# Stack of SSD, gated linear attention, MLP and attention layers

A Trainium2 kernel in raw Bass, and a series of changes to it. Each change is traced through the code, then its result is given.

The kernel runs one SSD and GLA mixer with an MLP, then a loop of LAYERS attention layers, over 256 tokens. Each weight product but that of gla_gk_w goes through quad: SyncE loads a weight tile into raw, ScalarE and VectorE split it into w_hi and w_lo, and TensorE adds three float32r products per k-tile into a pair of PSUM banks chosen by half. A block's banks are drained while the next block is already running, either through stage to a DRAM scratch (to_dram), into total (to_sum) or into hid. Other tiles are cut from one SBUF arena that the phases reuse in turn. Prog counts every engine's and DMA's semaphore increments, turns marks into waits (adding a per-trip gain inside loops), and pr.meet() has TensorE, ScalarE, VectorE and Pool wait for the pe, act, dve and pool counts, which leave DMA counts out.

## The inputs

The reference program's inputs, by name, type and shape:

~~~text
x: float32 [1, 256, 2048]
w_in: float32 [1, 2048, 20560]
ssd_conv_w: float32 [1, 4, 6144]
ssd_conv_b: float32 [1, 6144]
ssd_dt_bias: float32 [1, 64]
ssd_A_log: float32 [1, 64]
ssd_D: float32 [1, 64]
ssd_norm_w: float32 [1, 4096]
gla_gk_w: float32 [1, 16, 1024]
gla_gk_b: float32 [1, 1024]
gla_norm_w: float32 [1, 512]
w_ssd_branch: float32 [1, 4096, 2048]
w_gla_branch: float32 [1, 2048, 2048]
gate_bias: float32 [1, 2, 2048]
w_out: float32 [1, 2048, 2048]
ln1_g: float32 [1, 2048]
ln1_b: float32 [1, 2048]
w_up: float32 [1, 2048, 8192]
w_down: float32 [1, 8192, 2048]
ln2_g: float32 [1, 2048]
ln2_b: float32 [1, 2048]
norm_pre_2: float32 [2, 2048]
norm_post_2: float32 [2, 2048]
w_in_2: float32 [2, 2048, 5952]
a_q_norm_2: float32 [2, 128]
a_k_norm_2: float32 [2, 128]
b_q_norm_2: float32 [2, 512]
b_kv_norm_2: float32 [2, 256]
b_w_uq_2: float32 [2, 512, 768]
b_w_ukv_2: float32 [2, 256, 1024]
c_rpb_2: float32 [2, 4, 15, 31]
w_out_2: float32 [2, 2048, 2048]
~~~

## The kernel

This version passes the check below. Parts that the changes do not touch are left out, as marked.

~~~python
from contextlib import ExitStack, contextmanager
import numpy as np
import concourse.bass as bass
import concourse.mybir as mybir
F32 = mybir.dt.float32
F32R = mybir.dt.float32r
ALU = mybir.AluOpType
ACT = mybir.ActivationFunctionType
AX = mybir.AxisListType.X
ds = bass.ds
P = 128
S = 256
NT = S // P
D = 2048
KT = D // P
QK = 4
BLK = 512
RAW_RING = 4
SPLIT_RING = 2
SSD_IN = 2 * D
SSD_G, SSD_HG, SSD_P, SSD_N = 8, 8, 64, 128
SSD_H = SSD_G * SSD_HG
CONV_W = 4
CONV_T = 6
GLA_H, GLA_K, GLA_V, GLA_C, GLA_R = 4, 256, 512, 64, 16
FF = 4 * D
ALPHA = 2.0 ** 0.25
COL_Z = 0
COL_XBC = SSD_IN
COL_DT = COL_XBC + SSD_IN + 2 * SSD_G * SSD_N
COL_Q = COL_DT + SSD_H
COL_K = COL_Q + GLA_H * GLA_K
COL_V = COL_K + GLA_H * GLA_K
COL_G = COL_V + D
COL_GK = COL_G + D
COL_GATE = COL_GK + GLA_R
N_IN = COL_GATE + 2 * D
LAYERS = 2
HD = 128
A_H, A_KV, B_H, C_H = 8, 2, 4, 4
B_QL, B_KVL, B_ROPE = 512, 256, 64
GRID = 64
ROWS = S // GRID
WIN_R, WIN_C = 8, 16
UNIT_H = 4
# ... lines 46 to 58 left out
MASKED = -1.0e30
INPUTS = ["x", "w_in", "conv", "ssd_dt_bias", "ssd_A_log", "ssd_D", "ssd_norm_w", "gla_gk_w", "gla_gk_b",
# ... lines 61 to 63 left out
class Count:
    def __init__(self, prog, name, step=1):
        self.prog, self.name, self.step, self.n = prog, name, step, 0
        self.sem = prog.ctx.enter_context(prog.nc.semaphore(name))
    def up(self, instruction):
        instruction.then_inc(self.sem, self.step)
        self.n += self.step
        return self.now()
    def now(self, back=0):
        return Mark(self, self.n - back * self.step, tuple(self.prog.loops))
class Mark:
    def __init__(self, count, n, loops):
        self.count, self.n, self.loops = count, n, loops
class Loop:
    def __init__(self, prog, key, index, trips):
        self.key, self.index, self.trips = key, index, trips
        self.gain = prog.gains.get(key, {})
class Prog:
    def __init__(self, nc, ctx, gains):
        self.nc, self.ctx, self.gains, self.found = nc, ctx, gains, {}
        self.loops, self.counts, self.held, self.seen = [], {}, {}, {}
        self.n_loops = 0
        self.pe = self.count("pe")
        self.act = self.count("act")
        self.dve = self.count("dve")
        self.pool = self.count("pool")
    def count(self, name, step=1):
        self.counts[name] = Count(self, name, step)
        return self.counts[name]
    def wait(self, engine, *marks):
        for m in marks:
            if m is None:
                continue
            open_at = tuple(x for x in m.loops if x in self.loops)
            known = self.seen.get((engine, m.count.name))
            if m.loops == open_at and known and known[0] == m.loops and known[1] >= m.n:
                continue
            if m.loops == open_at:
                self.seen[engine, m.count.name] = (m.loops, m.n)
            value, index = m.n, None
            for loop in m.loops:
                gain = loop.gain.get(m.count.name, 0)
                if not gain:
                    continue
                if loop in self.loops:
                    term = loop.index * gain
                    index = term if index is None else index + term
                else:
                    value += (loop.trips - 1) * gain
            if index is None:
                if value > 0:
                    engine.wait_ge(m.count.sem, value)
            else:
                assert value > 0, m.count.name
                engine.wait_ge(m.count.sem, index + value)
    @contextmanager
    def loop(self, trips, apart=True):
        if apart:
            self.meet()
        key = self.n_loops
        self.n_loops += 1
        before = {k: c.n for k, c in self.counts.items()}
        self.seen = {}
        with self.nc.Fori(0, trips) as index:
            loop = Loop(self, key, index, trips)
            self.loops.append(loop)
            yield index
            if apart:
                self.meet()
            self.loops.pop()
        self.seen = {}
        self.found[key] = {}
        for k, c in self.counts.items():
            gain = c.n - before.get(k, 0)
            if gain:
                self.found[key][k] = gain
                c.n += (trips - 1) * gain
        if self.gains:
            assert self.found[key] == loop.gain, (key, self.found[key], loop.gain)
    def meet(self):
        nc = self.nc
        mine = [(nc.tensor, self.pe), (nc.scalar, self.act), (nc.vector, self.dve), (nc.gpsimd, self.pool)]
        for engine, _ in mine:
            for _, other in mine:
                self.wait(engine, other.now())
        self.held = {}
    def hold(self, what, *marks):
        self.held[what] = marks
    def free(self, engine, what):
        self.wait(engine, *self.held.get(what, ()))
    def T(self, f, *args, after=(), **kw):
        self.wait(self.nc.tensor, *after)
        return self.pe.up(f(*args, **kw))
    def A(self, f, *args, after=(), **kw):
        self.wait(self.nc.scalar, *after)
        return self.act.up(f(*args, **kw))
    def V(self, f, *args, after=(), **kw):
        self.wait(self.nc.vector, *after)
        return self.dve.up(f(*args, **kw))
    def G(self, f, *args, after=(), **kw):
        self.wait(self.nc.gpsimd, *after)
        return self.pool.up(f(*args, **kw))
def wide(ap, shape):
    return ap.to_broadcast(list(shape))
def emit(nc, ctx, gains, i, out, debug=None):
# ... lines 169 to 171 left out
    def sb(name, shape, dt=F32):
        return ctx.enter_context(nc.sbuf_tensor(name, shape, dt))
    def scratch(name, shape):
        kind = "ExternalOutput" if debug is not None and name in debug else "Internal"
        return nc.dram_tensor(name, shape, F32, kind=kind).ap()
    raw = sb("raw", [P, RAW_RING, QK, BLK])
    w_hi = sb("w_hi", [P, SPLIT_RING, QK, BLK], F32R)
    w_lo = sb("w_lo", [P, SPLIT_RING, QK, BLK], F32R)
    x_hi = sb("x_hi", [P, 2 * KT, S], F32R)
    x_lo = sb("x_lo", [P, 2 * KT, S], F32R)
    stage = sb("stage", [P, 2, NT, BLK])
    arena = sb("arena", [P, 14080])
    ident = sb("ident", [P, P])
    bank = [ctx.enter_context(nc.psum_tensor(f"bank{b}", [P, BLK], F32)) for b in range(8)]
    class Room:
        def __init__(self, at=0):
            self.at = at
        def __call__(self, *shape):
            n = int(np.prod(shape))
            a = arena[:, self.at:self.at + n]
            self.at += n
            assert self.at <= arena.shape[1], self.at
            if len(shape) == 2:
                a = a.rearrange("p (a b) -> p a b", a=shape[0])
            if len(shape) == 3:
                a = a.rearrange("p (a b c) -> p a b c", a=shape[0], b=shape[1])
            return a
# ... lines 199 to 203 left out
    skew = scratch("skew", [C_H * (2 * ROWS - 1), GRID, P])
    def rows(ap):
        return ap.rearrange("(t p) n -> p t n", p=P)
    s_raw = [pr.count(f"s_raw{n}", 16) for n in range(RAW_RING)]
    s_hi = pr.count("s_hi")
    s_lo = pr.count("s_lo")
    s_mm = pr.count("s_mm")
    s_dra = pr.count("s_dra")
    s_drv = pr.count("s_drv")
    s_st = [pr.count(f"s_st{n}", 16) for n in range(2)]
    d_in = pr.count("d_in", 16)
    d_late = pr.count("d_late", 16)
    d_out = pr.count("d_out", 16)
    at = {"quad": 0, "block": 0, "drain": None, "save": None, "turn": 0, "since": 0}
    def summed():
        return s_mm.now(at["since"])
    def load(to, source, *after, count=d_in):
        wait(act, *after)
        return count.up(act.dma_start(to, source))
    def store(to, source, *after):
        wait(act, *after)
        return d_out.up(act.dma_start(to, source))
    def quad(weight, x0, kts, n, banks, first, last):
        slot, half = at["quad"] % RAW_RING, at["quad"] % SPLIT_RING
        source = weight()
        wait(sp, s_lo.now(RAW_RING - 1))
        landed = s_raw[slot].up(sp.dma_start(raw[:, slot, 0:kts, 0:n], source))
        wait(act, landed, s_mm.now(SPLIT_RING - 1))
        hi = s_hi.up(act.activation(w_hi[:, half, 0:kts, 0:n], raw[:, slot, 0:kts, 0:n], ACT.Copy))
        wait(dve, hi)
        lo = s_lo.up(dve.tensor_tensor(w_lo[:, half, 0:kts, 0:n], raw[:, slot, 0:kts, 0:n],
                                       w_hi[:, half, 0:kts, 0:n].bitcast(F32), ALU.subtract))
        wait(pe, lo)
        for k in range(kts):
            for t in range(NT):
                tok = slice(t * P, t * P + P)
                a, b = first and k == 0, last and k == kts - 1
                o = bank[banks + t][:, 0:n]
                pe.matmul(o, x_hi[:, x0 + k, tok], w_lo[:, half, k, 0:n], start=a, stop=False)
                pe.matmul(o, x_hi[:, x0 + k, tok], w_hi[:, half, k, 0:n], start=False, stop=False)
                mm = pe.matmul(o, x_lo[:, x0 + k, tok], w_hi[:, half, k, 0:n], start=False, stop=b)
        s_mm.up(mm)
        at["quad"] += 1
    def drained(late=False):
        if at["drain"] is not None:
            at["save"] = at["drain"]()
            at["drain"] = None
        if not late:
            saved()
    def saved():
        if at["save"] is not None:
            at["save"]()
            at["save"] = None
    def block(weight, x0, kts, n, drain):
        half = at["block"] % 2
        wait(pe, s_drv.now())
        quads = max(1, kts // QK)
        for q in range(quads):
            quad(lambda: weight(q), x0 + q * QK, min(QK, kts), n, 2 * half, q == 0, q == quads - 1)
            if q == min(1, quads - 1):
                at["since"] = q + 1
                drained(late=True)
            elif q == 2:
                saved()
        saved()
        at["since"] = 0
        at["block"] += 1
        at["drain"] = lambda: drain(half, n)
    def weight_at(w, col, n):
        w = w.rearrange("(k p) n -> p k n", p=P)
        kts = min(QK, w.shape[1])
        def get(q):
            c = col
            if not isinstance(col, int):
                c = sp.snap(col)
            return w[:, q * kts:(q + 1) * kts, ds(c, n)]
        return get
    def segment(w, col, blocks, x0, drain, n=BLK):
        def one(j):
            block(weight_at(w, j * n + col, n), x0, KT, n, drain(j))
        def again(j):
            at["drain"] = lambda h=(at["block"] - 1) % 2: drain(j)(h, n)
        one(0)
        done = 1
        if blocks > 5:
            turns = (blocks - 1) // 2
            with pr.loop(turns, apart=False) as turn:
                again(turn * 2)
                one(turn * 2 + 1)
                one(turn * 2 + 2)
            again(2 * turns)
            done += 2 * turns
        for j in range(done, blocks):
            one(j)
    def to_dram(dest, col):
        def drain_of(j):
            def drain(half, n):
                wait(act, summed(), s_st[half].now())
                s_dra.up(act.activation(stage[:, half, 0, 0:n], bank[2 * half][:, 0:n], ACT.Copy))
                wait(dve, summed(), s_st[half].now(), s_dra.now())
                s_drv.up(dve.tensor_copy(stage[:, half, 1, 0:n], bank[2 * half + 1][:, 0:n]))
                full = s_drv.now()
                def save():
                    wait(act, full)
                    s_st[half].up(act.dma_start(rows(dest)[:, :, ds(j * BLK + col, n)], stage[:, half, :, 0:n]))
                return save
            return drain
        return drain_of
    def to_sum(total, add):
        def drain_of(j):
            def drain(half, n):
                wait(dve, summed())
                for t in range(NT):
                    to = total[:, t, j * BLK:j * BLK + n]
                    b = bank[2 * half + t][:, 0:n]
                    if add:
                        wait(dve, total_marks.get(j))
                        last = dve.tensor_tensor(to, b, to, ALU.add)
                    else:
                        last = dve.tensor_copy(to, b)
                total_marks[j] = s_drv.up(last)
            return drain
        return drain_of
    total_marks = {}
    TP = (6, 7)
    def transpose4(source, x0, t, *after, tiles=4):
        b = TP[at["turn"] % 2]
        at["turn"] += 1
        free(pe, b)
        wait(pe, *after)
        for k in range(tiles):
            last = pe.transpose(bank[b][:, k * P:(k + 1) * P], source[:, k * P:(k + 1) * P], ident[:, :])
        turned = pr.pe.up(last)
        full = bank[b][:, 0:tiles * P].rearrange("p (k n) -> p k n", k=tiles)
        hi, lo = x_hi[:, ds(x0, tiles), t * P:(t + 1) * P], x_lo[:, ds(x0, tiles), t * P:(t + 1) * P]
        free_set = s_mm.now()
        rounded = A(act.activation, hi, full, ACT.Copy, after=(turned, free_set))
        rest = V(dve.tensor_tensor, lo, full, hi.bitcast(F32), ALU.subtract, after=(rounded,))
        hold(b, rest)
        return rest
    def transpose_all(source, x0, *after):
        for t in range(NT):
            for k in range(0, KT, 4):
                last = transpose4(source[:, t, k * P:(k + 4) * P], x0 + k, t, *after)
        wait(pe, last)
    def row_of(w, n):
        return w.rearrange("(a n) -> a n", a=1).partition_broadcast(P) if len(w.shape) == 1 else w
    def inverse_root(to, sums, n, eps, *after):
        m = V(dve.tensor_scalar, to, sums, 1.0 / n, eps, ALU.mult, ALU.add, after=after)
        m = V(dve.reciprocal, to, to, after=(m,))
        return A(act.activation, to, to, ACT.Sqrt, after=(m,))
    def log1p_exp(to, x, e, u, *after):
        m = V(dve.scalar_tensor_tensor, e, x, -1.0, x, ALU.mult, ALU.max, after=after)
        m = A(act.activation, e, e, ACT.Exp, scale=-1.0, after=(m,))
        mu = V(dve.tensor_scalar, u, e, 1.0, None, ALU.add, after=(m,))
        ml = A(act.activation, to, u, ACT.Ln, after=(mu,))
        m = V(dve.scalar_tensor_tensor, e, u, -1.0, e, ALU.add, ALU.subtract, after=(mu,))
        m = V(dve.reciprocal, u, u, after=(m, ml))
        m = V(dve.tensor_tensor, e, e, u, ALU.mult, after=(m,))
        return V(dve.tensor_tensor, to, to, e, ALU.subtract, after=(m,))
    room = Room()
    xin = room(NT, D)
    loaded = load(ident[:, :], i["identity"])
    loaded = load(xin, rows(i["x"][0]))
    transpose_all(xin, 0, loaded)
    w_in = i["w_in"][0]
    def small(q):
        return w_in.rearrange("(k p) n -> p k n", p=P)[:, q * QK:(q + 1) * QK, ds(COL_DT, SSD_H)]
    block(small, 0, KT, SSD_H, to_dram(proj, COL_DT)(0))
    block(weight_at(w_in, COL_GK, GLA_R), 0, KT, GLA_R, to_dram(proj, COL_GK)(0))
    segment(w_in, COL_Z, (COL_DT - COL_Z) // BLK, 0, to_dram(proj, COL_Z))
    segment(w_in, COL_Q, (COL_GK - COL_Q) // BLK, 0, to_dram(proj, COL_Q))
    segment(w_in, COL_GATE, 2 * D // BLK, 0, to_dram(proj, COL_GATE))
    drained()
    if debug and "stop0" in debug:
        return finish(pr, out, xin, pr.pe.now())
    from_proj = lambda: wait(act, s_st[0].now(), s_st[1].now())
    from_proj()
    pr.meet()
    room = Room()
    TAB = 10
    tab = room(TAB, SSD_H)
    DT, AA, CS, EC, DW, DD = 0, 2, 4, 6, 8, 9
    tri = room(P)
    ones = room(P)
    t_a, t_b, t_c = room(NT, SSD_H), room(NT, SSD_H), room(NT, SSD_H)
    alog, bias = room(SSD_H), room(SSD_H)
    load(tri, i["causal"])
    load(t_a, rows(proj)[:, :, COL_DT:COL_DT + SSD_H])
    load(bias, row_of(i["ssd_dt_bias"][0], SSD_H))
    load(alog, row_of(i["ssd_A_log"][0], SSD_H))
    loaded = load(tab[:, DD, :], row_of(i["ssd_D"][0], SSD_H))
    m_ones = V(dve.memset, ones, 1.0)
    for t in range(NT):
        m = V(dve.tensor_tensor, t_a[:, t, :], t_a[:, t, :], bias, ALU.add, after=(loaded,))
    flat = lambda ap: ap.rearrange("p a b -> p (a b)")
    m = log1p_exp(flat(tab[:, DT:DT + 2, :]), flat(t_a), flat(t_b), flat(t_c), m)
    m = V(dve.scalar_tensor_tensor, flat(tab[:, DT:DT + 2, :]), flat(t_a), 0.0, flat(tab[:, DT:DT + 2, :]),
# ... lines 402 to 406 left out
    n2 = NT * SSD_H
    m = T(pe.matmul, bank[0][:, 0:n2], tri, flat(tab[:, AA:AA + 2, :]), start=True, stop=True, after=(m,))
    m2 = T(pe.matmul, bank[1][:, 0:n2], ones, flat(tab[:, AA:AA + 2, :]), start=True, stop=True, after=(m_ones,))
    mc = V(dve.tensor_copy, flat(tab[:, CS:CS + 2, :]), bank[0][:, 0:n2], after=(m2,))
    A(act.activation, flat(tab[:, EC:EC + 2, :]), flat(tab[:, CS:CS + 2, :]), ACT.Exp, after=(mc,))
# ... lines 412 to 414 left out
    CH = SSD_HG * SSD_P
    room_g = Room(room.at)
    gt = room_g(TAB, SSD_HG)
    xin = room_g(NT, CONV_T * P)
# ... lines 419 to 433 left out
    with pr.loop(SSD_G) as g:
# ... lines 435 to 481 left out
        HB = SSD_HG // 2
# ... lines 483 to 530 left out
    def branch_sum(w, parts):
        wait(dve, pr.act.now())
        for k in range(parts):
            segment(w[k * D:(k + 1) * D], 0, D // BLK, k * KT, to_sum(total, k > 0))
        drained()
    wait(pe, pr.dve.now())
    wait(dve, pr.act.now(), pr.pe.now(), pr.pool.now())
    branch_sum(i["w_ssd_branch"][0], 2)
    load(gate, rows(proj)[:, :, COL_GATE:COL_GATE + D], pr.pe.now(), pr.act.now(), pr.dve.now())
    loaded = load(grow, row_of(i["gate_bias"][0, 0], D))
    def gated_total(*after):
        for t in range(NT):
            m = V(dve.tensor_tensor, gate[:, t, :], gate[:, t, :], grow, ALU.add, after=after)
            m = A(act.activation, gate[:, t, :], gate[:, t, :], ACT.Sigmoid, after=(m,))
            m = V(dve.tensor_tensor, total[:, t, :], total[:, t, :], gate[:, t, :], ALU.mult,
                  after=(m, s_drv.now()))
        return m
    m = gated_total(loaded)
    stored = store(rows(gated), total, m)
    pr.meet()
    for e in (pe, act, dve):
        wait(e, stored)
    wait(act, stored)
    room = Room()
    low = room(NT, GLA_R)
    lowt = room(S)
    tri64, sum64, last64 = room(P), room(P), room(2)
    most, least = room(GLA_C), room(GLA_C)
    gnw = room(GLA_V)
    load(low, rows(proj)[:, :, COL_GK:COL_GK + GLA_R])
    load(tri64, i["causal64"])
    load(most, i["most64"])
    load(least, i["least64"])
    load(sum64, i["blocks64"])
    load(last64, i["columns64"])
# ... lines 566 to 578 left out
    o = room(NT, GLA_V)
    G(pool.memset, att, 0.0)
    with pr.loop(GLA_H) as h:
        pp = rows(proj)
        load(gkw[0:GLA_R, :], i["gla_gk_w"][0][:, ds(h * GLA_K, GLA_K)])
        load(gkw[GLA_R:GLA_R + 1, :], i["gla_gk_b"][:, ds(h * GLA_K, GLA_K)])
        load(q, pp[:, :, ds(h * GLA_K + COL_Q, GLA_K)])
        load(k, pp[:, :, ds(h * GLA_K + COL_K, GLA_K)])
        m_in = load(v, pp[:, :, ds(h * GLA_V + COL_V, GLA_V)])
        m_g = load(gg, pp[:, :, ds(h * GLA_V + COL_G, GLA_V)], count=d_late)
        for t in range(NT):
            m = T(pe.matmul, bank[0][:, t * GLA_K:(t + 1) * GLA_K], lowt[0:GLA_R + 1, t * P:(t + 1) * P],
                  gkw[0:GLA_R + 1, :], start=True, stop=True, after=(m_in,))
        m = V(dve.tensor_copy, flat(e1), bank[0][:, :], after=(m,))
        m = log1p_exp(flat(gk), flat(e1), flat(e2), flat(e3), m)
# ... lines 594 to 680 left out
    drained()
    def residual_norm(source, g_row, b_row, dest, *after):
        big = room_n(NT, D)
        grow, brow, mean, var = room_n(D), room_n(D), room_n(2, 1), room_n(2, 1)
# ... lines 685 to 701 left out
    transpose_all(total, 0, m)
    wait(dve, pr.pe.now(), stored)
    hid = Room(NT * D)(2, NT, BLK)
    m0 = V(dve.memset, total, 0.0)
    wait(dve, m0)
    with pr.loop(FF // D) as f:
        total_marks.clear()
        wait(dve, s_drv.now())
        def to_hidden(j):
            def drain(half, n):
                free(dve, ("hid", half))
                wait(dve, summed())
                for t in range(NT):
                    b = bank[2 * half + t][:, 0:n]
                    m1 = V(dve.tensor_scalar, hid[:, half, t, :], b, 0.0, None, ALU.max)
                    wait(dve, m1)
                    last = dve.tensor_tensor(hid[:, half, t, :], hid[:, half, t, :], b, ALU.mult)
                full = s_drv.up(last)
                for t in range(NT):
                    m = transpose4(hid[:, half, t, :], KT + 4 * j, t, full)
                hold(("hid", half), pr.pe.now())
            return drain
        for j in range(D // BLK):
            block(weight_at(i["w_up"][0], f * D + j * BLK, BLK), 0, KT, BLK, to_hidden(j))
        drained()
        def down(q, j):
            w = i["w_down"][0].rearrange("(f k p) n -> f p k n", p=P, k=KT)
            return w[ds(f_sp, 1), :, q * QK:(q + 1) * QK, j * BLK:(j + 1) * BLK].rearrange("a p k n -> (a p) k n")
        wait(pe, pr.dve.now())
        for j in range(D // BLK):
            f_sp = sp.snap(f)
            block(lambda q, j=j: down(q, j), KT, KT, BLK, to_sum(total, True)(j))
        drained()
        m_down = s_drv.now()
    room_n = Room(NT * D)
    m, stored = residual_norm(rows(residual), i["ln2_g"][0], i["ln2_b"][0], residual, m_down, stored)
    if debug and "stop1" in debug:
        return finish(pr, out, total, m)
    pr.meet()
    wait(act, stored)
    with pr.loop(LAYERS) as l:
        def row2(w, n):
            return w.rearrange("(a l) n -> a (l n)", a=1)[:, ds(l * n, n)].partition_broadcast(P)
        def weight2(w, row_tiles, col, n):
            w = w.rearrange("l (k p) n -> p (l k) n", p=P)
            kts = min(QK, row_tiles)
            def get(q):
                first = sp.snap(l * row_tiles + q * kts)
                c = col if isinstance(col, int) else sp.snap(col)
                return w[:, ds(first, kts), ds(c, n)]
            return get
        def segment2(w, blocks, drain):
            def one(j):
                block(weight2(w, KT, j * BLK, BLK), 0, KT, BLK, drain(j))
            for j in range(blocks):
                one(j)
        room = Room()
        xr, hn, grow, ssq = room(NT, D), room(NT, D), room(D), room(2, 1)
        load(xr, rows(residual))
        loaded = load(grow, row2(i["norm_pre_2"], D))
        for t in range(NT):
# ... lines 763 to 766 left out
        transpose_all(hn, 0, m)
        segment2(i["w_in_2"], N_IN2 // BLK, to_dram(proj2, 0))
        rest = N_IN2 % BLK
        block(weight2(i["w_in_2"], KT, N_IN2 - rest, rest), 0, KT, rest, to_dram(proj2, N_IN2 - rest)(0))
        drained()
        pr.meet()
        room = Room()
        DR = 2 * ROWS - 1
        DC = 2 * WIN_C - 1
        osum = room(NT, D)
        edge = room(P)
        m = V(dve.memset, edge, 0.0)
        rpb = i["c_rpb_2"].rearrange("l h a b -> (l h) a b")
        for hh in range(C_H):
            loaded = load(edge[hh * DR:(hh + 1) * DR, GRID - WIN_C:GRID - WIN_C + DC],
                          rpb[ds(l * C_H + hh, 1), WIN_R - ROWS:WIN_R - ROWS + DR, :].rearrange("a r c -> (a r) c"), m)
        skewed = store(skew, wide(edge[0:C_H * DR, :].unsqueeze(1), [C_H * DR, GRID, P]), loaded)
        cq, ckv = room(NT, B_QL), room(NT, B_KVL)
        gq, gkv, sq = room(B_QL), room(B_KVL), room(4, 1)
        junk = room(B_QL)
        wait(act, s_st[0].now(), s_st[1].now())
        load(cq, rows(proj2)[:, :, C2_CQ:C2_CQ + B_QL])
        load(ckv, rows(proj2)[:, :, C2_CKV:C2_CKV + B_KVL])
        load(gq, row2(i["b_q_norm_2"], B_QL))
        loaded = load(gkv, row2(i["b_kv_norm_2"], B_KVL))
        ma = None
        for n, (x, g, w, tiles) in enumerate(((cq, gq, B_QL, 4), (ckv, gkv, B_KVL, 2))):
            for t in range(NT):
                s = sq[:, 2 * n + t, :]
                ma = A(act.activation, junk[:, 0:w], x[:, t, :], ACT.Square, accum_out=s, after=(loaded, ma))
                m = inverse_root(s, s, w, 1e-6, ma)
                m = V(dve.scalar_tensor_tensor, x[:, t, :], x[:, t, :], s, g, ALU.mult, ALU.mult, after=(m,))
                m = transpose4(x[:, t, :], KT + 4 * n, t, m, tiles=tiles)
        wait(pe, m)
        for col, n in ((0, BLK), (BLK, B_H * (HD + B_ROPE) - BLK)):
            block(weight2(i["b_w_uq_2"], B_QL // P, col, n), KT, B_QL // P, n, to_dram(latent, col)(0))
        for col in (0, BLK):
            block(weight2(i["b_w_ukv_2"], B_KVL // P, col, BLK), KT + 4, B_KVL // P, BLK,
                  to_dram(latent, 2 * BLK + col)(0))
        drained()
        wait(act, s_st[0].now(), s_st[1].now())
        UW = UNIT_H * HD
        pr.meet()
        room = Room(NT * D)
        small = room(6, 8)
        work_at = room.at
        def rope(x, heads, n, cos, sin, tmp, *after):
            q4 = n // 4
            split = lambda a: a.rearrange("p h (b s e) -> p h b s e", b=2, s=2)
            xs, ts = split(x), split(tmp)
            ss = sin.rearrange("p (b s e) -> p b s e", b=2, s=2)
            for s in range(2):
                for hh in range(heads):
                    m = V(dve.tensor_tensor, ts[:, hh, :, s, :], xs[:, hh, :, 1 - s, :], ss[:, :, s, :], ALU.mult,
                          after=after)
            m2 = V(dve.tensor_tensor, x, x, wide(cos.unsqueeze(1), [P, heads, n]), ALU.mult, after=(m,))
            return V(dve.tensor_tensor, x, x, tmp, ALU.add, after=(m2,))
        def head_norm(x, n, g, stat, tmp, *after):
            m = V(dve.tensor_tensor, tmp, x, x, ALU.mult, after=after)
            m = V(dve.tensor_reduce, stat, tmp, AX, ALU.add, after=(m,))
            m = inverse_root(stat, stat, HD, 1e-6, m)
            m = V(dve.tensor_tensor, x, x, wide(stat.unsqueeze(2), [P, n, HD]), ALU.mult, after=(m,))
            return V(dve.tensor_tensor, x, x, wide(g.unsqueeze(1), [P, n, HD]), ALU.mult, after=(m,))
        def turn_heads(to, source, banks, width, *after):
            heads = to.shape[1]
            for hh in range(heads):
                b = bank[banks[hh // 2 % len(banks)]]
                for t in range(NT):
                    m = T(pe.transpose, b[0:width, (hh % 2) * S + t * P:(hh % 2) * S + (t + 1) * P],
                          source(hh, t), ident[:, :], after=after)
                if hh % 2 or hh == heads - 1:
                    n = hh % 2 + 1
                    m = A(act.activation, to[0:width, hh - n + 1:hh + 1, :],
                          b[0:width, 0:n * S].rearrange("p (h n) -> p h n", h=n), ACT.Copy, after=(m,))
            return m
        def attend(parts, value, probs, pt, scale, bias, out_col, gate, m_gate, *after):
            m_p = []
            for t in range(NT):
# ... lines 845 to 921 left out
        QW = HD + B_ROPE
# ... lines 923 to 927 left out
        gt2 = room(NT, UW)
        lat = rows(latent)
        load(q, lat[:, :, 0:B_H * QW])
        load(kv, lat[:, :, 2 * BLK:4 * BLK])
        load(kr, p2[:, :, C2_KR:C2_KR + B_ROPE])
        load(cos, rows(i["cos64"]))
        m_in = load(sin, rows(i["sin64"]))
        m_gate = load(gt2, p2[:, :, C2_BG:C2_BG + UW], count=d_late)
        m = m_in
        for t in range(NT):
            m = rope(q[:, t, :].rearrange("p (h n) -> p h n", n=QW)[:, :, HD:QW], B_H, B_ROPE, cos[:, t, :],
                     sin[:, t, :], tmp, m)
            m = rope(kr[:, t:t + 1, :], 1, B_ROPE, cos[:, t, :], sin[:, t, :], tmp[:, 0:1, :], m)
        turn_heads(qt, lambda h, t: q[:, t, h * QW:h * QW + HD], (0, 1), HD, m)
        turn_heads(kt_, lambda h, t: kv[:, t, h * 2 * HD:h * 2 * HD + HD], (2, 3), HD, m)
        turn_heads(qpe, lambda h, t: q[:, t, h * QW + HD:(h + 1) * QW], (4, 5), B_ROPE, m)
        m = turn_heads(kpe, lambda h, t: kr[:, t, :], (6,), B_ROPE, m)
        flat_q = q.rearrange("p t n -> p (t n)")
        attend([(lambda h: qt[:, h, :], lambda h: kt_[:, h, :]),
                (lambda h: qpe[0:B_ROPE, h, :], lambda h: kpe[0:B_ROPE, 0, :])],
               lambda h, kt: kv[:, kt, h * 2 * HD + HD:(h + 1) * 2 * HD],
               [probs_b(stage, t) for t in range(NT)], pt, QW ** -0.5, None, A_H * HD, gt2, m_gate, m)
        pr.meet()
        room = Room(work_at)
        q, k, v, gt2 = room(NT, UW), room(NT, UW), room(NT, UW), room(NT, UW)
        qt, kt_, pt = room(C_H, S), room(C_H, S), room(UNIT_H, S)
        bias, mask = room(NT, C_H * S), room(NT, S)
        for to, c in ((q, C2_Q), (k, C2_K), (v, C2_V)):
            load(to, p2[:, :, c:c + UW])
        wait(act, skewed)
        load(mask, rows(i["window"]))
        for r in range(ROWS):
            part = slice((r % 2) * GRID, (r % 2 + 1) * GRID)
            for hh in range(C_H):
                m_in = load(bias[part, r // 2, hh * S:(hh + 1) * S].rearrange("p (a b) -> p a b", a=ROWS),
                            bass.AP(skew.tensor, (hh * DR + ROWS - 1 - r) * GRID * P + GRID - 1,
                                    [[P - 1, GRID], [GRID * P, ROWS], [1, GRID]]))
        m_gate = load(gt2, p2[:, :, C2_G:C2_G + UW], count=d_late)
        for t in range(NT):
            bt = bias[:, t, :].rearrange("p (h n) -> p h n", h=C_H)
            mb = V(dve.tensor_tensor, bt, bt, wide(mask[:, t, :].unsqueeze(1), [P, C_H, S]), ALU.add, after=(m_in,))
        turn_heads(qt, lambda h, t: q[:, t, h * HD:(h + 1) * HD], (0, 1), HD, m_in)
        m = turn_heads(kt_, lambda h, t: k[:, t, h * HD:(h + 1) * HD], (2, 3), HD, m_in)
        attend([(lambda h: qt[:, h, :], lambda h: kt_[:, h, :])], lambda h, kt: v[:, kt, h * HD:(h + 1) * HD],
               [a.rearrange("p t n -> p (t n)").rearrange("p (h n) -> p h n", h=UNIT_H) for a in (q, k)],
               pt, HD ** -0.5, bias.rearrange("p t (h n) -> p t h n", h=C_H), (A_H + B_H) * HD, gt2, m_gate, m, mb)
# ... lines 974 to 977 left out
        wait(dve, pr.pe.now())
        segment2(i["w_out_2"], D // BLK, to_sum(total, False))
        drained()
        room = Room(NT * D)
        xr, grow, junk2, sq2 = room(NT, D), room(D), room(D), room(2, 1)
        load(xr, rows(residual), pr.pe.now(), pr.dve.now())
        loaded = load(grow, row2(i["norm_post_2"], D))
        wait(act, s_drv.now(), pr.dve.now())
        ma = None
        for t in range(NT):
            ma = A(act.activation, junk2, total[:, t, :], ACT.Square, accum_out=sq2[:, t, :], after=(ma,))
            m = inverse_root(sq2[:, t, :], sq2[:, t, :], D, 1e-6, ma)
            m = V(dve.scalar_tensor_tensor, total[:, t, :], total[:, t, :], sq2[:, t, :], grow, ALU.mult, ALU.mult,
                  after=(m, loaded))
            m = V(dve.tensor_tensor, total[:, t, :], total[:, t, :], xr[:, t, :], ALU.add, after=(m,))
        stored = store(rows(residual), total, m)
        wait(act, stored)
    return finish(pr, out, total, pr.dve.now())
def probs_b(stage, t):
    return stage[:, t, :, :].rearrange("p a n -> p (a n)").rearrange("p (h n) -> p h n", h=UNIT_H)
def finish(pr, out, value, *after):
    act = pr.nc.scalar
    pr.wait(act, *after)
    d_out = pr.counts["d_out"]
    d_out.up(act.dma_start(out[0].rearrange("(t p) n -> p t n", p=P), value))
    pr.wait(act, d_out.now(), pr.counts["s_st0"].now(), pr.counts["s_st1"].now())
    return pr.found
def constants():
    j, t = np.arange(P)[:, None], np.arange(P)[None, :]
    same = (j // GLA_C) == (t // GLA_C)
    most = np.where((j % GLA_C) <= np.arange(GLA_C)[None, :], np.finfo(np.float32).max, 0.0)
    c = {"most64": most, "least64": -most, "identity": j == t, "causal": j <= t, "causal64": (j <= t) & same, "blocks64": same,
         "columns64": (np.arange(P)[:, None] // GLA_C) == np.arange(2)[None, :]}
    tok = np.arange(S)
    for n, name in ((HD, "128"), (B_ROPE, "64")):
        half = n // 2
        freq = (np.float32(1.0) / (np.float32(10000.0) ** (np.arange(0, half, 2, dtype=np.float32) / np.float32(half)))).astype(np.float32)
        parts_c, parts_s = [], []
        for pos in (tok // GRID, tok % GRID):
            ang = pos.astype(np.float32)[:, None] * freq[None, :]
            parts_c += [np.cos(ang), np.cos(ang)]
            parts_s += [-np.sin(ang), np.sin(ang)]
        c["cos" + name], c["sin" + name] = np.concatenate(parts_c, 1), np.concatenate(parts_s, 1)
    col = tok % GRID
    first = np.clip(col - WIN_C // 2, 0, GRID - WIN_C)[:, None]
    c["window"] = np.where((col[None, :] >= first) & (col[None, :] < first + WIN_C), 0.0, MASKED)
    return {k: np.ascontiguousarray(v, dtype=np.float32) for k, v in c.items()}
def conv_layout(w, b):
    both = np.concatenate([w[0], b], axis=0)
    x, bc = both[:, :SSD_IN], both[:, SSD_IN:]
    x = x.reshape(CONV_W + 1, SSD_G, CONV_T - 2, P)
    bc = bc.reshape(CONV_W + 1, 2, SSD_G, P).transpose(0, 2, 1, 3)
    both = np.concatenate([x, bc], axis=2)
    return np.ascontiguousarray(both.transpose(1, 3, 2, 0).reshape(SSD_G, P, CONV_T * (CONV_W + 1)))
def build(nc, shapes, out_shape, debug=None):
    def one(nc, gains):
        i = {n: nc.dram_tensor(f"in_{n}", s, F32, kind="ExternalInput").ap() for n, s in shapes.items()}
        out = nc.dram_tensor("out", out_shape, F32, kind="ExternalOutput").ap()
        with ExitStack() as ctx:
            return emit(nc, ctx, gains, i, out, debug)
    return one
def kernel(**inputs):
    import concourse.bacc as bacc
    from concourse.bass_utils import run_bass_kernel_spmd
    arrays = {n: np.ascontiguousarray(a) for n, a in inputs.items() if n not in ("ssd_conv_w", "ssd_conv_b")}
    arrays["conv"] = conv_layout(np.asarray(inputs["ssd_conv_w"]), np.asarray(inputs["ssd_conv_b"]))
    arrays.update(constants())
# ... lines 1045 to 1052 left out
~~~

## The check

Each version is built for the chip and then run in the instruction-level simulator with its race detector on. The run must end, and the outputs must be finite and agree with the reference within bounds. A version can fail by a data race (a PSUM bank conflict among them), a semaphore race, a deadlock, NaN or inf, wrong values, a read of memory that it has not written, or a refusal by the build. The simulator fills memory that was never written with NaN and refuses most reads of bytes that still belong to an earlier tile.

## Change 1, to the kernel above

This one passes the check and is taken as given; a later change starts from it.

~~~diff
--- before.py
+++ after.py
@@ -302,11 +302,8 @@
                 s_dra.up(act.activation(stage[:, half, 0, 0:n], bank[2 * half][:, 0:n], ACT.Copy))
                 wait(dve, summed(), s_st[half].now(), s_dra.now())
                 s_drv.up(dve.tensor_copy(stage[:, half, 1, 0:n], bank[2 * half + 1][:, 0:n]))
-                full = s_drv.now()
-                def save():
-                    wait(act, full)
-                    s_st[half].up(act.dma_start(rows(dest)[:, :, ds(j * BLK + col, n)], stage[:, half, :, 0:n]))
-                return save
+                wait(pool, s_drv.now())
+                s_st[half].up(pool.dma_start(rows(dest)[:, :, ds(j * BLK + col, n)], stage[:, half, :, 0:n]))
             return drain
         return drain_of
     def to_sum(total, add):
~~~

## Change 2, to the kernel above

~~~diff
--- before.py
+++ after.py
@@ -262,10 +262,7 @@
             quad(lambda: weight(q), x0 + q * QK, min(QK, kts), n, 2 * half, q == 0, q == quads - 1)
             if q == min(1, quads - 1):
                 at["since"] = q + 1
-                drained(late=True)
-            elif q == 2:
-                saved()
-        saved()
+                drained()
         at["since"] = 0
         at["block"] += 1
         at["drain"] = lambda: drain(half, n)
~~~

Inside block, the drain and its save now run together after the second quad, or after the only one, instead of the save following later. Two things are to be checked: whether ScalarE's wait on s_drv can always be met by work queued ahead of the remaining quads, and whether every save is still issued once, with s_st gains matching in each pr.loop.

At `q == min(1, quads - 1)` ScalarE's queue holds the w_hi copies of quads 0 and 1, the drain's copy from the bank, then save's `wait(act, full)`. The mark full is VectorE's `tensor_copy` into stage. Ahead of it VectorE has, from this block, only the two w_lo subtractions, fed by w_hi copies already issued. Its own waits name s_dra, raised by the copy just ahead on ScalarE, `s_st[half]` from two blocks earlier, and `summed()`. With `at["since"]` at 2, `summed()` stops at the previous block's last quad. None of these needs quad 2, so the wait is always met. A block of one quad has q and `at["since"]` at 0 and 1, with the same order.

`drained()` stores the result of `at["drain"]()` in `at["save"]`, and `saved()` calls it and clears it at once; to_sum and to_hidden return None, which is skipped. In segment's loop each trip runs two drains, that of `again(turn * 2)` and that of `one(turn * 2 + 1)`, on opposite halves. Each s_st gains 16 per trip, and no save is pending across the loop's edge.

Verdict: it passes the check.

Result: the version passed the check.

## Change 3, on top of change 1

This one passes the check and is taken as given; a later change starts from it.

~~~diff
--- before.py
+++ after.py
@@ -214,15 +214,15 @@
     d_in = pr.count("d_in", 16)
     d_late = pr.count("d_late", 16)
     d_out = pr.count("d_out", 16)
-    at = {"quad": 0, "block": 0, "drain": None, "save": None, "turn": 0, "since": 0}
+    at = {"quad": 0, "block": 0, "drain": None, "turn": 0, "since": 0}
     def summed():
         return s_mm.now(at["since"])
     def load(to, source, *after, count=d_in):
-        wait(act, *after)
-        return count.up(act.dma_start(to, source))
+        wait(pool, *after)
+        return count.up(pool.dma_start(to, source))
     def store(to, source, *after):
-        wait(act, *after)
-        return d_out.up(act.dma_start(to, source))
+        wait(pool, *after)
+        return d_out.up(pool.dma_start(to, source))
     def quad(weight, x0, kts, n, banks, first, last):
         slot, half = at["quad"] % RAW_RING, at["quad"] % SPLIT_RING
         source = weight()
@@ -244,16 +244,10 @@
                 mm = pe.matmul(o, x_lo[:, x0 + k, tok], w_hi[:, half, k, 0:n], start=False, stop=b)
         s_mm.up(mm)
         at["quad"] += 1
-    def drained(late=False):
+    def drained():
         if at["drain"] is not None:
-            at["save"] = at["drain"]()
+            at["drain"]()
             at["drain"] = None
-        if not late:
-            saved()
-    def saved():
-        if at["save"] is not None:
-            at["save"]()
-            at["save"] = None
     def block(weight, x0, kts, n, drain):
         half = at["block"] % 2
         wait(pe, s_drv.now())
@@ -262,10 +256,7 @@
             quad(lambda: weight(q), x0 + q * QK, min(QK, kts), n, 2 * half, q == 0, q == quads - 1)
             if q == min(1, quads - 1):
                 at["since"] = q + 1
-                drained(late=True)
-            elif q == 2:
-                saved()
-        saved()
+                drained()
         at["since"] = 0
         at["block"] += 1
         at["drain"] = lambda: drain(half, n)
@@ -374,7 +365,7 @@
     drained()
     if debug and "stop0" in debug:
         return finish(pr, out, xin, pr.pe.now())
-    from_proj = lambda: wait(act, s_st[0].now(), s_st[1].now())
+    from_proj = lambda: wait(pool, s_st[0].now(), s_st[1].now())
     from_proj()
     pr.meet()
     room = Room()
@@ -547,7 +538,7 @@
     pr.meet()
     for e in (pe, act, dve):
         wait(e, stored)
-    wait(act, stored)
+    wait(pool, stored)
     room = Room()
     low = room(NT, GLA_R)
     lowt = room(S)
@@ -735,7 +726,7 @@
     if debug and "stop1" in debug:
         return finish(pr, out, total, m)
     pr.meet()
-    wait(act, stored)
+    wait(pool, stored)
     with pr.loop(LAYERS) as l:
         def row2(w, n):
             return w.rearrange("(a l) n -> a (l n)", a=1)[:, ds(l * n, n)].partition_broadcast(P)
@@ -781,7 +772,7 @@
         cq, ckv = room(NT, B_QL), room(NT, B_KVL)
         gq, gkv, sq = room(B_QL), room(B_KVL), room(4, 1)
         junk = room(B_QL)
-        wait(act, s_st[0].now(), s_st[1].now())
+        wait(pool, s_st[0].now(), s_st[1].now())
         load(cq, rows(proj2)[:, :, C2_CQ:C2_CQ + B_QL])
         load(ckv, rows(proj2)[:, :, C2_CKV:C2_CKV + B_KVL])
         load(gq, row2(i["b_q_norm_2"], B_QL))
@@ -801,7 +792,7 @@
             block(weight2(i["b_w_ukv_2"], B_KVL // P, col, BLK), KT + 4, B_KVL // P, BLK,
                   to_dram(latent, 2 * BLK + col)(0))
         drained()
-        wait(act, s_st[0].now(), s_st[1].now())
+        wait(pool, s_st[0].now(), s_st[1].now())
         UW = UNIT_H * HD
         pr.meet()
         room = Room(NT * D)
@@ -951,7 +942,7 @@
         bias, mask = room(NT, C_H * S), room(NT, S)
         for to, c in ((q, C2_Q), (k, C2_K), (v, C2_V)):
             load(to, p2[:, :, c:c + UW])
-        wait(act, skewed)
+        wait(pool, skewed)
         load(mask, rows(i["window"]))
         for r in range(ROWS):
             part = slice((r % 2) * GRID, (r % 2 + 1) * GRID)
@@ -988,16 +979,16 @@
                   after=(m, loaded))
             m = V(dve.tensor_tensor, total[:, t, :], total[:, t, :], xr[:, t, :], ALU.add, after=(m,))
         stored = store(rows(residual), total, m)
-        wait(act, stored)
+        wait(pool, stored)
     return finish(pr, out, total, pr.dve.now())
 def probs_b(stage, t):
     return stage[:, t, :, :].rearrange("p a n -> p (a n)").rearrange("p (h n) -> p h n", h=UNIT_H)
 def finish(pr, out, value, *after):
-    act = pr.nc.scalar
-    pr.wait(act, *after)
+    pool = pr.nc.gpsimd
+    pr.wait(pool, *after)
     d_out = pr.counts["d_out"]
-    d_out.up(act.dma_start(out[0].rearrange("(t p) n -> p t n", p=P), value))
-    pr.wait(act, d_out.now(), pr.counts["s_st0"].now(), pr.counts["s_st1"].now())
+    d_out.up(pool.dma_start(out[0].rearrange("(t p) n -> p t n", p=P), value))
+    pr.wait(pool, d_out.now(), pr.counts["s_st0"].now(), pr.counts["s_st1"].now())
     return pr.found
 def constants():
     j, t = np.arange(P)[:, None], np.arange(P)[None, :]
~~~

## Change 4, on top of change 2

~~~diff
--- before.py
+++ after.py
@@ -244,16 +244,10 @@
                 mm = pe.matmul(o, x_lo[:, x0 + k, tok], w_hi[:, half, k, 0:n], start=False, stop=b)
         s_mm.up(mm)
         at["quad"] += 1
-    def drained(late=False):
+    def drained():
         if at["drain"] is not None:
-            at["save"] = at["drain"]()
+            at["drain"]()
             at["drain"] = None
-        if not late:
-            saved()
-    def saved():
-        if at["save"] is not None:
-            at["save"]()
-            at["save"] = None
     def block(weight, x0, kts, n, drain):
         half = at["block"] % 2
         wait(pe, s_drv.now())
@@ -735,7 +729,7 @@
     if debug and "stop1" in debug:
         return finish(pr, out, total, m)
     pr.meet()
-    wait(act, stored)
+    wait(pool, stored)
     with pr.loop(LAYERS) as l:
         def row2(w, n):
             return w.rearrange("(a l) n -> a (l n)", a=1)[:, ds(l * n, n)].partition_broadcast(P)
~~~

The function saved and the at["save"] handling are removed, drained now calls at["drain"]() and ignores its result, and the wait for stored before the LAYERS loop moves from ScalarE to Pool. Two things are to be checked: whether the dma_start inside to_dram's save is issued for every block, and whether ScalarE's first load(xr, rows(residual)) is ordered after the store to residual.

In to_dram, drain fills stage and ends in `return save`; the `act.dma_start` into `rows(dest)` and its `s_st[half].up` stand only inside save. The new `drained()` calls `at["drain"]()` and drops what it returns. The two narrow blocks and the segments of 20, 12 and 8 blocks make 42 stores into proj, and none is issued. With s_st never raised, its marks are 0 and have no loop gain, so `if value > 0:` emits no wait and from_proj stops nothing. ScalarE goes on to `load(t_a, rows(proj)[:, :, COL_DT:COL_DT + SSD_H])`, which reads 128 by 2 by 64 elements that were never written and that the simulator has filled with NaN.

The wait for stored now holds only Pool, while `load(xr, rows(residual))` is on ScalarE's queue and `pr.meet()` counts no DMA. That load is not ordered after the store to residual, a second fault. The LAYERS loop comes after the SSD phase, so the NaN in proj is met first.

Verdict: it produces NaN or inf.

Result: the version produced NaN or inf.

~~~text
NonfiniteError: proj has 16384 nan elements, 100%
~~~

## Change 5, on top of change 3

~~~diff
--- before.py
+++ after.py
@@ -726,7 +726,7 @@
     if debug and "stop1" in debug:
         return finish(pr, out, total, m)
     pr.meet()
-    wait(pool, stored)
+    wait(act, stored)
     with pr.loop(LAYERS) as l:
         def row2(w, n):
             return w.rearrange("(a l) n -> a (l n)", a=1)[:, ds(l * n, n)].partition_broadcast(P)
~~~

The wait for stored before the LAYERS loop moves from Pool to ScalarE, while load and store remain on Pool's queue. Two things are to be checked: whether Pool's first load(xr, rows(residual)) is ordered after the d_out completion of the store to residual, and whether that store has finished reading total before xr is loaded over the same arena columns.

In the version it starts from, `store` and `load` both issue with `pool.dma_start`, so the store to residual and `load(xr, rows(residual))` are on Pool's queue. After this diff the lines between them give Pool only `pr.meet()`, once printed and once from pr.loop, over the counts pe, act, dve and pool. `wait(act, stored)` stops ScalarE's sequencer but raises no act count, so a meet passes nothing of it on to Pool. The load names no mark either. In the first trip Pool therefore issues the load without having waited for the store's d_out increments.

The same missing wait leaves the columns of total without a d_out wait before xr is loaded over them. The Trainium skill, "DMA: Bandwidth & Descriptors", separates the two hazards: within one engine's queue, a later descriptor's completion proves that an earlier one has finished reading, but not that it has finished writing. The write of residual is what stays open, so the load of xr can read residual before the store's data has landed, a data race on residual.

Verdict: it fails with a data race.

Result: the version failed with a data race.

~~~text
RaceCondition: Single-core race (core 0)
READ(residual) without proper synchronization with prior op WRITE(residual) that updates d_out to 48, but this READ only waited on d_out >= 32. Both are SDMA packets (numbered per (queue, engine) ring, over the whole run, in the order their producers registered them): prior is packets on SWDGE queue 0 (qPoolDynamic) engines 0,1,2,3,4,5,6,7,8,9,10,11,12,13,14,15 (#141 on engine 0); current is packets on SWDGE queue 0 (qPoolDynamic) engines 0,1,2,3,4,5,6,7,8,9,10,11,12,13,14,15 (#142 on engine 0): same ring (engine 0), but no packet from #141 up to (not including) #142 carries DMB, and a bit on  [cut]
[cut]
~~~
